# A change to a kernel

A Trainium2 kernel in raw Bass. Each change is traced through the code before it is run; then its result is given, and at the end why.

## The inputs

From the reference program:

~~~python
D_MODEL = 1024
BATCH = 1
SEQ = 256
DEPTH = 1
DEC_BATCH = 8
DEC_SEQ = 1
PAST_LEN = 1024
PAGE_SIZE = 128
CONV_WIDTH = D_MODEL // 4
CONV_K = 3
ATTN_HEAD_DIM = 64
ATTN_HEADS = (D_MODEL - CONV_WIDTH) // ATTN_HEAD_DIM
ATTN_WIDTH = ATTN_HEADS * ATTN_HEAD_DIM
D_MIX = CONV_WIDTH + ATTN_WIDTH
D_IN_PROJ = 3 * CONV_WIDTH + 3 * ATTN_WIDTH
DILATED_PATTERNS = ((128, 1), (512, 4), (2048, 16))
WINDOW_MAX = max(w for w, _ in DILATED_PATTERNS)
ATTN_SCALE = 1.0 / math.sqrt(ATTN_HEAD_DIM)
N_BUCKETS = 32
MAX_DISTANCE = WINDOW_MAX
MEM_TOKENS = 256
MEM_HEADS = 4
MEM_HEAD_DIM = D_MODEL // MEM_HEADS
MEM_WIDTH = MEM_HEADS * MEM_HEAD_DIM
MEM_SCALE = 1.0 / math.sqrt(MEM_HEAD_DIM)
N_EXPERTS = 32
TOP_K = 4
D_FF = D_MODEL
SWIGLU_LIMIT = 7.0
SWIGLU_ALPHA = 1.702
EXPERT_BLOCK = 128
LN_EPS = 1e-5
DEEPNORM_ALPHA = (2 * DEPTH) ** 0.25
DEEPNORM_BETA = (8 * DEPTH) ** -0.25
NEG_INF = -1e30
kernel_name = 'hymba_conv_dilated_attn_moe_decoder_step'
~~~

The reference program's inputs, by name, type and shape:

~~~text
x_prompt: float32 [1, 256, 1024]
x_sample: float32 [8, 1, 1024]
mem_prompt: float32 [1, 256, 1024]
cache_win_k: float32 [1, 8, 1024, 12, 64]
cache_win_v: float32 [1, 8, 1024, 12, 64]
state_conv: float32 [1, 8, 2, 256]
cache_mem_k: float32 [1, 8, 256, 4, 256]
cache_mem_v: float32 [1, 8, 256, 4, 256]
rel_bias_table: float32 [32, 12]
w_in: float32 [1, 1024, 3072]
w_conv: float32 [1, 3, 256]
w_out: float32 [1, 1024, 1024]
ln1_g: float32 [1, 1024]
ln1_b: float32 [1, 1024]
w_mem_q: float32 [1, 1024, 1024]
w_mem_k: float32 [1, 1024, 1024]
w_mem_v: float32 [1, 1024, 1024]
w_mem_o: float32 [1, 1024, 1024]
ln2_g: float32 [1, 1024]
ln2_b: float32 [1, 1024]
w_router: float32 [1, 1024, 32]
b_router: float32 [1, 32]
w_gate_up: float32 [1, 32, 1024, 2048]
b_gate_up: float32 [1, 32, 2048]
w_down: float32 [1, 32, 1024, 1024]
b_down: float32 [1, 32, 1024]
ln3_g: float32 [1, 1024]
ln3_b: float32 [1, 1024]
~~~

## The kernel

This version passes the check below. Parts that the changes do not touch are left out, as marked.

~~~python
import math
from contextlib import ExitStack
import numpy as np
import concourse.bass as bass
from concourse import mybir
F32 = mybir.dt.float32
BF16 = mybir.dt.bfloat16
F32R = mybir.dt.float32r
I32 = mybir.dt.int32
ALU = mybir.AluOpType
ACT = mybir.ActivationFunctionType
AX = mybir.AxisListType
P = 128
D = 1024
DC = D // P
NP_ = 256
NS = 8
T = NP_ + NS
TCH = [(0, P), (P, P), (2 * P, NS)]
CW = 256
H = 12
E = 64
AW = H * E
# ... lines 24 to 26 left out
MT = 256
NX = 32
# ... lines 29 to 35 left out
RING = 12
SHIFTS = 16
# ... lines 38 to 44 left out
GB0, GC0, HH0, Q0, K0, V0 = 0, 2, 4, 6, 12, 18
# ... lines 46 to 76 left out
        at[k] = (off, v.shape[1])
        off += v.shape[1]
    return np.concatenate(list(parts.values()), 1).astype(np.float32), at
# ... lines 80 to 86 stand in the diff
    s += [("wout", i) for i in range(4)] + [("wmq", i) for i in range(4)]
    for i in MEM_PAIRS:
        s += [("mqb", i), ("mk", 2 * i), ("mk", 2 * i + 1)]
    s += [("mv", b) for b in range(NS)] + [("wmo", i) for i in range(4)]
    return s
# ... lines 92 to 97 stand in the diff
ROUND = 4 * PER_EXPERT
def decoder_layer(nc, x_prompt, x_sample, mem_prompt, cache_win_k, cache_win_v, state_conv, cache_mem_k,
                  cache_mem_v, rel_bias_table, w_in, w_conv, w_out, ln1_g, ln1_b, w_mem_q, w_mem_k, w_mem_v,
                  w_mem_o, ln2_g, ln2_b, w_router, b_router, w_gate_up, b_gate_up, w_down, b_down, ln3_g,
                  ln3_b, const, y_prompt, y_sample, o_wk, o_wv, o_conv, o_mk, o_mv, o_sk, o_sv, o_sconv):
    ctx = ExitStack()
# ... lines 104 to 117 stand in the diff
        psf = ps[:, :, :].rearrange("p b n -> p (b n)")
        scratch_bias = nc.dram_tensor("scratch_bias", [H, SHIFTS, 384], F32, kind="Internal").ap()
        scratch_q = nc.dram_tensor("scratch_q", [NS, AW], F32, kind="Internal").ap()
        scratch_mq = nc.dram_tensor("scratch_mq", [NS, D], F32, kind="Internal").ap()
        scratch_self = nc.dram_tensor("scratch_self", [NS, H], F32, kind="Internal").ap()
        top = [0]
        def region(n):
            a = top[0]
            top[0] += n
            return a
        def view(a, *dims):
            n = int(np.prod(dims))
            v = arena[:, a:a + n] if a < ARENA else late[:, a - ARENA:a - ARENA + n]
            if len(dims) == 2:
                return v.rearrange("p (a b) -> p a b", a=dims[0])
            if len(dims) == 3:
                return v.rearrange("p (a b c) -> p a b c", a=dims[0], b=dims[1])
            return v
        a_const = region(NCONST)
        cst = view(a_const, NCONST)
        def con(name):
            a, n = CONST_AT[name]
            return cst[:, a:a + n]
        ident = con("ident")
# ... lines 142 to 150 left out
        xT = view(a_xT, DC, T)
        a_xh = region(3 * D)
        xh = view(a_xh, 3, D)
        a_bgu = region(2 * D)
        bgu3 = view(a_bgu, D).bitcast(BF16)
        xs3 = view(a_bgu + D, D // 2).bitcast(BF16)
        a_proj = region(24 * T)
        proj = view(a_proj, 24, T)
        mqT = view(a_proj + Q0 * T, DC, T)
        ks_nat = view(a_proj, AW)
        vs_nat = view(a_proj + AW, AW)
        knat = view(a_proj + V0 * T, 2, AW)
        a_mix = region(DC * T)
        mixT = view(a_mix, DC, T)
        a_memT = region(DC * MT)
        memT = view(a_memT, DC, MT)
        memkT = view(a_memT, DC, MT)
        memk_nat = view(a_xh, 2, D)
        qs_nat = view(a_xh + 2 * D, D)
        a_ss = region(200)
        ssc = view(a_ss, 200)
        assert top[0] <= ARENA, (top[0], ARENA)
# ... lines 173 to 195 stand in the diff
        par = tiny(6 + 4 * DC)
        wc = par[:, 0:6].rearrange("p (k c) -> p k c", k=3)
        gcol, bcol = ([par[:, 6 + DC * (2 * i + j):6 + DC * (2 * i + j) + DC] for i in range(2)] for j in range(2))
        par_rows = view(a_xh + D + 384, P)
# ... lines 200 to 204 left out
        tab = tiny(H)
        tab8 = tiny(NS * H)
# ... lines 207 to 211 left out
        dself = tiny(H)
# ... lines 213 to 237 left out
        lgt, gtm, eqm, cum, posm, gat, rex = (view(m2 + 96 * i, 3, NX) for i in (0, 1, 2, 3, 5, 6, 7))
        msk = view(m2 + 384, 48).bitcast(BF16).rearrange("p (t e) -> p t e", t=3)
        lgTs = view(m2 + 768, T)
        top8 = view(m2 + 768 + T, 3, 8)
# ... lines 242 to 249 stand in the diff
        s_ident = sem("s_ident")
        s_x0 = sem("s_x0")
        s_par = sem("s_par")
# ... lines 253 to 258 left out
        s_zero = sem("s_zero")
        s_xT = sem("s_xT")
        s_xT_out = sem("s_xT_out")
        s_mT = sem("s_mT")
        s_mT_out = sem("s_mT_out")
        s_xhi = sem("s_xhi")
        s_xlo = sem("s_xlo")
        s_whi = sem("s_whi")
        s_wlo = sem("s_wlo")
        s_wused = sem("s_wused")
        s_bgu = sem("s_bgu")
        s_bcut = sem("s_bcut")
        s_brest = sem("s_brest")
# ... lines 272 to 275 left out
        s_bt = sem("s_bt")
        s_bt_out = sem("s_bt_out")
        s_bscr = sem("s_bscr")
# ... lines 279 to 284 stand in the diff
        s_ka = sem("s_ka")
        s_mr = sem("s_mr")
        s_alpha = sem("s_alpha")
        s_first = sem("s_first")
        s_yz = sem("s_yz")
        s_spread = sem("s_spread")
        s_conv = sem("s_conv")
        s_sc = sem("s_sc")
        s_nm = sem("s_nm")
        s_ex = sem("s_ex")
        s_pn = sem("s_pn")
# ... lines 296 to 299 left out
        s_kq = sem("s_kq")
# ... lines 301 to 315 left out
        s_selfd = sem("s_selfd")
# ... lines 317 to 361 left out
        def loads(n):
            return {"wk": 3, "wv": 3, "qb": 0, "mqb": 0}.get(STREAM[n][0], 1)
        def landed_at(n):
            return 16 * sum(loads(m) for m in range(n % RING, n + 1, RING))
        LBASE = [16 * sum(loads(m) for m in range(s, NPRE, RING)) for s in range(RING)]
        def arrived(eng, key):
            n = AT[key]
            if key[0] in ("qb", "mqb"):
                if key[0] == "qb":
                    eng.wait_ge(s_spread, 16 * (key[1] + 1))
                else:
                    eng.wait_ge(s_mq[key[1]], 16)
                return
            eng.wait_ge(landed[n % RING], landed_at(n))
        def slot(key):
            return ring[:, AT[key] % RING, :]
        def quarters(key):
            return slot(key).rearrange("p (k n) -> p k n", k=4)
        def halves(key):
            return slot(key).rearrange("p (k n) -> p k n", k=2)
        DENSE = ["win"] * 6 + ["wmv"] * 2 + ["wmk"] * 2 + ["wout"] * 2 + ["wmq"] * 2 + ["wmo"] * 2
        GROUP0 = {w: DENSE.index(w) for w in ("win", "wmv", "wmk", "wout", "wmq", "wmo")}
        TILE0 = {"win": 0, "wmv": 24, "wmk": 28, "wout": 32, "wmq": 40, "wmo": 48}
        def reader_done(eng, n):
            what, i = STREAM[n]
            if what == "xp":
                eng.wait_ge(s_xT, DC)
# ... lines 389 to 395 stand in the diff
                else:
                    per = 2 if what in ("wmv", "wmk") else 4
                    eng.wait_ge(s_dn, TILE0[what] + per * (i // 2 + 1))
            elif what == "qb":
                eng.wait_ge(s_kq, 2 * i + 2)
            elif what == "wk":
                eng.wait_ge(s_kr, i + 1)
            elif what == "mqb":
                by_dve, by_pool = ([o.index(b) for b in (2 * i, 2 * i + 1) if b in o] for o in (BY_DVE, BY_POOL))
                if by_dve:
                    eng.wait_ge(s_kr2, max(by_dve) + 1)
                if by_pool:
                    eng.wait_ge(s_kq, NS + max(by_pool) + 1)
            elif what == "mk":
                if i in BY_ACT:
                    eng.wait_ge(s_ka, BY_ACT.index(i) + 1)
                else:
                    summed = BY_DVE + tuple(b for b in BY_POOL if b not in BY_ACT)
                    eng.wait_ge(s_kr2, summed.index(i) + 1)
            else:
                eng.wait_ge(s_sav, i // 4 + 1 + (2 if what == "mv" else 0))
        def expert_slot(m):
            m %= ESLOTS
            return extra[m] if m < 4 else ring[:, (NPRE + m - 4) % RING, :]
        def expert_landed(m):
            m %= ESLOTS
            return landed_extra[m] if m < 4 else landed[(NPRE + m - 4) % RING]
# ... lines 423 to 428 stand in the diff
            if p % 4 == 3:
                eng.wait_ge(s_dn, p + 1)
            else:
                eng.wait_ge(s_wused, 3 * (p // 4) + p % 4 + 1)
        WPIECES = 2 * 12
# ... lines 434 to 439 left out
        def _(sp):
            sp.dma_start(ident, const[:, 0:P]).then_inc(s_ident, 16)
            for j in range(2):
# ... lines 443 to 445 left out
                if j == 0:
                    sp.dma_start(xh[0:NS, 2, :], x_sample.rearrange("b s d -> (b s) d")).then_inc(s_ident, 16)
            sp.dma_start(cst[:, P:NCONST], const[:, P:NCONST]).then_inc(s_const, 16)
            sp.dma_start(tab[0:NX, :], rel_bias_table).then_inc(s_const, 16)
            sp.dma_start(xh[0:2 * NS, 0, 0:CW], state_conv[0].rearrange("b k c -> (b k) c")).then_inc(s_const, 16)
            for n, (what, i) in enumerate(STREAM):
# ... lines 452 to 465 left out
                elif what in ("wk", "wv"):
# ... lines 467 to 471 left out
                    sp.dma_start(two[:, 1, 0:AW], c[896:PAST]).then_inc(done, 16)
# ... lines 473 to 475 left out
            def item_load(e0, m):
                e, i = e0 + m // PER_EXPERT, m % PER_EXPERT
                dst, done = expert_slot(m), expert_landed(m)
                if i < 8:
                    src = gate_rows[bass.ds(e, 1), i * P:(i + 1) * P, :].rearrange("a p n -> (a p) n")
                    sp.dma_start(dst, src).then_inc(done, 16)
                else:
                    src = down_rows[bass.ds(e, 1), (i - 8) * 2 * P:(i - 7) * 2 * P, :].rearrange(
                        "a (k p) n -> p (a k) n", p=P)
                    sp.dma_start(dst.rearrange("p (k n) -> p k n", k=2), src).then_inc(done, 16)
# ... lines 486 to 524 left out
            for t in (LORDER[1], LORDER[0], LORDER[2]):
# ... lines 526 to 529 left out
                if t < 2:
                    sp.dma_start(yp[:, t, :], yo[:, t, :]).then_inc(s_yst, 16)
                else:
                    sp.dma_start(y_sample.rearrange("b s d -> (b s) d"), yo[0:NS, 2, :]).then_inc(s_yst, 16)
# ... lines 534 to 538 left out
        def _(pool):
            nc.gpsimd.memset(tab[NX:NX + 1, :], 1.0).then_inc(s_zero, 1)
            pool.wait_ge(s_zero, 1)
            nc.gpsimd.memset(xs3, 0.0).then_inc(s_xz, 1)
            pool.wait_ge(s_xz, 1)
            pool.wait_ge(s_const, 48)
            nc.gpsimd.tensor_copy(tab8[0:NX + 1, :].rearrange("p (b h) -> p b h", b=NS),
                                  tab[0:NX + 1, :].unsqueeze(1).broadcast_to((NX + 1, NS, H))).then_inc(s_zero, 1)
            pool.dma_start(par_rows[0:6, :], w_conv[0].rearrange("k (c p) -> (k c) p", p=P)).then_inc(s_par, 16)
            for i, v in enumerate((ln1_g, ln1_b, ln2_g, ln2_b)):
                pool.dma_start(par_rows[6 + DC * i:6 + DC * i + DC, :], v[0].rearrange("(c p) -> c p", p=P)).then_inc(
                    s_par, 16)
            with nc.allow_non_contiguous_dma(reason="one router bias per row"):
                pool.dma_start(brc[0:NX, :], b_router[0].rearrange("(e a) -> e a", a=1)).then_inc(s_par, 16)
            for i in range(3):
                pool.dma_start(bgu_f[NX * i:NX * i + NX, :], b_gate_up[0]).then_inc(s_bgu, 16)
            pool.dma_start(o_sconv[0, :, 0, :], state_conv[0, :, 1, :]).then_inc(s_stored, 16)
# ... lines 556 to 561 stand in the diff
                dst = ring[:, n % RING, 0:2 * width].rearrange("p (b n) -> p b n", b=2)
                pool.dma_start(dst, src[2 * i:2 * i + 2].unsqueeze(0).broadcast_to((P, 2, width))).then_inc(
                    done, 16)
            def products(kq, kk, width, b):
                arrived(pool, (kq, b // 2))
                arrived(pool, (kk, b))
                q = slot((kq, b // 2))[:, (b % 2) * width:(b % 2 + 1) * width]
                k = halves((kk, b))[:, :, 0:width]
                nc.gpsimd.tensor_tensor(k, k, q.unsqueeze(1).broadcast_to((P, 2, width)), ALU.mult).then_inc(
                    s_kq, 1)
# ... lines 572 to 582 stand in the diff
            pool.dma_start(rows(o_wk), knat).then_inc(s_kvst, 16)
            pool.dma_start(flat(o_sk), ks_nat[0:NS, :]).then_inc(s_kvst, 16)
            pool.dma_start(flat(o_sv), vs_nat[0:NS, :]).then_inc(s_kvst, 16)
# ... lines 586 to 591 left out
            pool.wait_ge(s_selfd, 1)
            pool.dma_start(scratch_self, dself[0:NS, :]).then_inc(s_selfw, 16)
# ... lines 594 to 596 left out
                    s_selfw, 16)
            mrows = lambda o: o[0, 0].rearrange("m h e -> m (h e)").rearrange("(k p) n -> p k n", p=P)
# ... lines 599 to 605 stand in the diff
                spread("mqb", scratch_mq, D, i, s_mq[i])
            for b in BY_POOL:
                products("mqb", "mk", D, b)
# ... lines 609 to 611 left out
            pool.dma_start(g3[:, 0, :], ln3_g.broadcast_to((P, D))).then_inc(s_g3, 16)
            pool.dma_start(g3[:, 1, :], ln3_b.broadcast_to((P, D))).then_inc(s_g3, 16)
            pool.wait_ge(s_yz, 1)
            pool.dma_start(yb[0:NX], b_down[0].rearrange("e (h n) -> e h n", h=2)).then_inc(s_first, 16)
            for t in range(2):
                pool.wait_ge(s_x2b, t + 1)
                nc.gpsimd.tensor_tensor(x3[:, t, 2, :], rest[:, t, :], x3[:, t, 1, :], ALU.subtract).then_inc(s_x3, 1)
# ... lines 619 to 621 left out
            nc.gpsimd.tensor_tensor(y1, y1, g3[:, 0, :], ALU.mult).then_inc(s_y1, 1)
            pool.wait_ge(s_y1, 1)
            nc.gpsimd.tensor_tensor(y1, y1, g3[:, 1, :], ALU.add).then_inc(s_y1, 1)
        @block.scalar
# ... lines 626 to 636 stand in the diff
            def high_part(p):
                if p >= WPIECES:
                    return
                if p % 2 == 0:
                    arrived(act, ("win", p // 2))
                if p >= 2:
                    piece_used(act, p - 2)
                nc.scalar.copy(w_hi[p % 2], win_piece(p)).then_inc(s_whi, 1)
            high_part(0)
            for g in range(6):
                for p in range(4 * g, 4 * g + 4):
                    high_part(p + 1)
# ... lines 649 to 664 stand in the diff
                parts = ((0, 256), (256, 512)) if wide_ else ((0, 128), (128, 384))
                for c, (a, z) in enumerate(parts):
                    src = ps[:, 4 + b, a:z] if wide_ else lg[:, b, a:z]
                    nc.scalar.activation(lg[:, b, a:z], src, ACT.Exp, bias=nm[:, b, c:c + 1],
                                         accum_out=sm[:, b, c:c + 1]).then_inc(s_ex, 1)
            def pt_out(h, n):
# ... lines 671 to 673 left out
                nc.scalar.copy(pt[:, h % 2, 0:n], ps[:, 6, 0:n]).then_inc(s_pt_out, 1)
            def av_out(h):
                act.wait_ge(s_av, h + 1)
                r = E * (h % 2)
                nc.scalar.copy(mixT[r:r + E, 2 + h // 2, 0:NP_], ps[r:r + E, 7, 0:NP_]).then_inc(s_av_out, 1)
            for step in range(H + 2):
# ... lines 680 to 686 left out
                if f is not None and f % 2 == 1:
                    g = f // 2
                    for m in range(2):
                        n = 24 + 2 * g + m
                        dst = (memv if g < 2 else memk_nat)[:, m, 512 * (g % 2):512 * (g % 2) + 512]
                        dense_out(n, dst, 512)
            def sample_exp(k, n, own_score):
# ... lines 694 to 696 left out
                if own_score:
                    nc.scalar.activation(es[0:n, 256:257], ssm[0:n, 0:1], ACT.Exp,
                                         bias=ssm[0:n, 2:3]).then_inc(s_sex, 1)
            def sample_av_out(k, width):
                for g in range(2):
                    act.wait_ge(s_sav, 2 * k + g + 1)
                    nc.scalar.copy(avs[:, g, 0:width], psf[:, 2048 + 1024 * g:2048 + 1024 * g + width]).then_inc(
                        s_sav_out, 1)
            def layer_norm(k):
                for t, (_, n) in enumerate(TCH):
# ... lines 707 to 709 left out
                    nc.scalar.activation(xh[0:n, t, :], psf[0:n, 512 * ROWB[t]:512 * ROWB[t] + D], ACT.Identity,
                                         bias=mv[0:n, t, 1:2], scale=rstd[0:n, t, 1:2]).then_inc(s_xh, 1)
# ... lines 712 to 757 left out
            for t, (_, n) in enumerate(TCH):
# ... lines 759 to 762 left out
                nc.scalar.copy(x3[:, t, 0, :] if t < 2 else xs3[0:n, :], psf[0:n, 512 * b:512 * b + D]).then_inc(
# ... lines 764 to 775 left out
            nc.scalar.copy(xTe, ps[:, 6:8, :].rearrange("p b (c n) -> p (b c) n", n=P)).then_inc(e_gx_out, 1)
            def pair(it, last=False):
                for a in range(2):
                    act.wait_ge(e_g2, 2 * it + (a + 1))
                    nc.scalar.activation(sg_, g2, ACT.Sigmoid, scale=1.702).then_inc(e_sig, 1)
                    if a == 1 and not last:
                        act.wait_ge(e_gx, it + 2)
                        nc.scalar.copy(xTe, ps[:, 6:8, :].rearrange("p b (c n) -> p (b c) n", n=P)).then_inc(
                            e_gx_out, 1)
                    act.wait_ge(e_at, 2 * it + (a + 2))
                    nc.scalar.copy(actT, ps[:, 2, :].rearrange("p (q n) -> p q n", q=4)).then_inc(e_at_out, 1)
                act.wait_ge(e_dn, 2 * it + 2)
                if last:
                    nc.scalar.copy(yb[:, 0, :], ps[:, 4, :]).then_inc(e_yb, 1)
                else:
                    nc.scalar.copy(yb, ps[:, 4:6, :]).then_inc(e_yb, 1)
# ... lines 792 to 796 left out
        def _(dve):
            own = [0]
            def link(ins):
                own[0] += 1
                ins.then_inc(dve_own, 1)
                dve.wait_ge(dve_own, own[0])
            dve.wait_ge(s_const, 48)
            def low_parts(p0, p1):
                for p in range(p0, p1):
# ... lines 806 to 825 stand in the diff
            nc.vector.tensor_copy(bself[0:NS * H, :], ps[0:NS * H, 5, 32:33]).then_inc(s_bt_out, 1)
# ... lines 827 to 856 stand in the diff
                    link(nc.vector.scalar_tensor_tensor(o, u[:, c, 0:NP_ - back], wc[:, tap, c:c + 1], o,
                                                        ALU.mult, ALU.add))
# ... lines 859 to 890 stand in the diff
                nc.vector.tensor_scalar(nm[:, b, :], mx[:, b, :], -1.0, None, ALU.mult).then_inc(s_nm, 1)
            def head_norm(h, parts):
                b = h % 2
                dve.wait_ge(s_ex, 2 * h + 2)
                link(nc.vector.reciprocal(rs[:, b, :], sm[:, b, :]))
                for c, (a, z) in enumerate(parts):
                    ins = nc.vector.tensor_scalar(lg[:, b, a:z], lg[:, b, a:z], rs[:, b, c:c + 1], None, ALU.mult)
                    ins.then_inc(s_pn, 1)
            def key_sums(kk, width, heads, b, n_products, done):
                dve.wait_ge(s_kq, n_products)
                n = width // heads
# ... lines 902 to 907 stand in the diff
                for c in range(2):
                    for h in range(MH):
                        k = halves(("mk", b))[:, c, MT * h:MT * h + MT]
                        q = slot(("mqb", b // 2))[:, (b % 2) * D + MT * h:(b % 2) * D + MT * h + MT]
                        to = (c * NS + b) * MH + h
                        ins = nc.vector.tensor_tensor_reduce(k, k, q, 1.0, 0.0, ALU.mult, ALU.add,
                                                             ssc[:, to:to + 1])
                ins.then_inc(s_kr2, 1)
# ... lines 916 to 922 stand in the diff
            for c in range(DC):
                dve.wait_ge(s_mkT, c + 1)
                nc.vector.tensor_copy(memkT[:, c, :], ps[:, 4 + c % 4, 0:MT]).then_inc(s_mkT_out, 1)
            def sample_softmax(k, heads):
# ... lines 927 to 935 left out
                nc.vector.tensor_scalar(ssm[0:n, 2:3], ssm[0:n, 1:2], -1.0, None, ALU.mult).then_inc(s_snm, 1)
# ... lines 937 to 941 left out
                nc.vector.tensor_scalar(es[0:n, 0:w], es[0:n, 0:w], ssm[0:n, 4:5], None, ALU.mult).then_inc(s_spn, 1)
# ... lines 943 to 946 left out
                if k == 0:
                    nc.vector.tensor_tensor(selfw[0:NS, 0:n], ps[0:NS, 6, 0:n], con("own")[0:NS, :],
                                            ALU.mult).then_inc(s_spT_out, 1)
                nc.vector.tensor_copy(pts[:, :, 0:n], ps[:, 5, 0:2 * n].rearrange("p (c n) -> p c n", c=2)).then_inc(
                    s_spT_out, 1)
            def sample_pick(k):
                for g in range(2):
# ... lines 954 to 956 left out
                    for c in range(HP if k == 0 else DC):
# ... lines 958 to 963 left out
                        else:
                            nc.vector.tensor_copy(mixT[:, c, c0:c0 + 4], lanes[:, c // 2, :]).then_inc(s_sat_out, 1)
            def residual(n0):
                for n in range(n0, n0 + DC):
                    dve.wait_ge(s_dn, n + 1)
                    x = xT[:, n - n0, :]
                    nc.vector.scalar_tensor_tensor(x, x, ALPHA, ps[:, n % 4, 0:T], ALU.mult, ALU.add).then_inc(
# ... lines 971 to 1132 left out
            nc.vector.tensor_tensor(gat, rex, wide(rsum.unsqueeze(2)), ALU.mult).then_inc(s_rt_out, 1)
# ... lines 1134 to 1136 left out
            nc.vector.tensor_scalar(xT, xT, ALPHA, None, ALU.mult).then_inc(s_alpha, 1)
            dve.wait_ge(s_rt, 4)
            for half in range(2):
                nc.vector.tensor_copy(SelT[0:NX, half, :], ps[0:NX, 3, 0:T]).then_inc(s_rt_out, 1)
# ... lines 1141 to 1145 left out
            def swiglu(k):
                dve.wait_ge(e_u2, k + 2)
                nc.vector.scalar_tensor_tensor(u2, u2, 1.0, g2, ALU.add, ALU.mult).then_inc(e_mul, 1)
# ... lines 1149 to 1151 left out
                nc.vector.tensor_tensor(act_, u2, sg_, ALU.mult).then_inc(e_act, 1)
            def add_scattered(n):
                dve.wait_ge(e_y_out, DC * n + 1)
                for c in range(DC):
                    dve.wait_ge(e_y, DC * n + (c + 1))
                    nc.vector.tensor_tensor(xT[:, c, :], xT[:, c, :], ps[:, 2 + c % 2, 0:T], ALU.add).then_inc(
# ... lines 1158 to 1162 left out
            with dve.Fori(0, pairs) as it:
# ... lines 1164 to 1167 left out
                nc.vector.tensor_copy(SelT[:, 0, :], ps[:, 3, 0:T]).then_inc(e_st_out, 1)
                nc.vector.tensor_copy(SelT[0:64, 1, :], ps[64:P, 3, 0:T]).then_inc(e_st_out, 1)
                nc.vector.tensor_copy(SelT[64:P, 1, :], ps[0:64, 3, 0:T]).then_inc(e_st_out, 1)
# ... lines 1171 to 1182 left out
        def _(pe):
            mm = nc.tensor.matmul
            tp = nc.tensor.transpose
            pe.wait_ge(s_ident, 32)
            x2 = halves(("xp", 0))
# ... lines 1188 to 1220 stand in the diff
            def dense_half(what, i, tiles):
                arrived(pe, (what, i))
# ... lines 1223 to 1225 left out
                for j in range(count):
# ... lines 1227 to 1230 left out
                    for k in range(4):
                        kk = 4 * (i % 2) + k
# ... lines 1233 to 1237 left out
            def columns(x):
                return [(lambda n: ps[:, n % 4, 0:T],
                         lambda w, k, kk, j=j: w[:, k, P * j:P * j + P],
                         lambda w, k, kk: x[:, kk, :]) for j in range(4)]
            def token_rows(x):
                return [(lambda n: ps[:, n % 4, :],
                         lambda w, k, kk, m=m: x[:, kk, P * m:P * m + P],
                         lambda w, k, kk: w[:, k, :]) for m in range(2)]
            def win_half(i):
                for p in (2 * i, 2 * i + 1):
                    pe.wait_ge(s_wlo, p + 1)
                    for j in range(4):
                        n = 4 * (i // 2) + j
                        if p % 4 == 0 and n >= 4:
                            pe.wait_ge(s_dn_out, n - 3)
# ... lines 1253 to 1261 stand in the diff
                    if p % 4 < 3:
                        ins.then_inc(s_wused, 1)
# ... lines 1264 to 1273 stand in the diff
            for i in range(6, 12):
# ... lines 1275 to 1281 stand in the diff
            for k, (src, t) in enumerate([(V0, 0), (V0, 1), (V0, 2), (K0, 0), (K0, 1), (K0, 2)]):
                turn(k + 1, proj[:, src:src + HP, :], TCH[t][0], TCH[t][1], HP)
            def scores(h):
# ... lines 1285 to 1290 left out
                mm(ps[:, b, P:3 * P], q[:, P:2 * P], k[:, 0:2 * P], start=True, stop=True).then_inc(s_sc, 1)
# ... lines 1292 to 1298 left out
            def values(h):
# ... lines 1300 to 1303 left out
                v = vnat[:, :, E * h:E * h + E]
                mm(ps[r:r + E, 7, 0:P], v[:, 0, :], pt[:, h % 2, 0:P], start=True, stop=True)
# ... lines 1306 to 1312 stand in the diff
                if 1 <= step <= H:
                    probs_turned(step - 1)
                if step >= 2:
                    values(step - 2)
                f = FILL.get(step)
# ... lines 1318 to 1328 left out
            def sample_attention(k, heads, vv, width):
# ... lines 1330 to 1350 left out
                for g in range(2):
                    terms = [0, 1, 2] if k == 0 else [0, 1]
# ... lines 1353 to 1404 left out
            turn(7, mqT, NP_, NS, DC)
            for h in range(H, H + MH + 2):
                j = h - H
                if j < MH:
# ... lines 1409 to 1415 stand in the diff
                                     memkT[:, 2 * j + ec, :], start=(ec == 0), stop=(ec == 1))
                    ins.then_inc(s_sc, 1)
# ... lines 1418 to 1616 left out
~~~

## The check

Each version is built for the chip and then run in the instruction-level simulator with its race detector on. The run must end, and the outputs must be finite and agree with the reference within bounds. A version can fail by a data race, a semaphore race, a deadlock, NaN or inf, wrong values, a read of memory that it has not written, or a refusal by the build. The simulator fills memory that was never written with NaN and refuses most reads of bytes that still belong to an earlier tile. The race detector takes semaphore waits and drains, with what follows from them, as order. Queue order serves between TensorE's matmuls and transposes, except in the row-tile case below; on another engine it does not order a compute instruction's write after an earlier compute instruction's read, whatever the distance. It also counts as data races, when nothing orders them, two engines on one PSUM bank and 32-partition quadrant, reads included; two matmuls from different row tiles of one tiling mode into one bank and quadrant; and two Pool instructions in which different Q7 cores both read or both write the same 16 partitions, the cores being counted from each operand's start partition. A wait on an engine's compute instruction covers its earlier compute instructions. Most reads of SBUF or PSUM bytes last written under another tensor's name are refused, padding included.

## Change 1, to the kernel above

~~~diff
--- before.py
+++ after.py
@@ -80,7 +80,7 @@
 CONST, CONST_AT = constants()
 NCONST = CONST.shape[1]
 def stream():
-    s = [("xp", 0), ("mp", 0)] + [("win", i) for i in range(12)]
+    s = [("xp", 0)] + [("win", i) for i in range(4)] + [("mp", 0)] + [("win", i) for i in range(4, 12)]
     for i in range(4):
         s += [("qb", i), ("wk", 2 * i), ("wk", 2 * i + 1), ("wmv", i)]
     s += [("wmk", i) for i in range(4)] + [("wv", b) for b in range(NS)]
@@ -92,6 +92,7 @@
 STREAM = stream()
 AT = {key: n for n, key in enumerate(STREAM)}
 NPRE = len(STREAM)
+NATB = (4, 4, 6, 0, 2, 4, 6, 4)
 FILL = {1: 0, 2: 1, 4: 2, 5: 3, 7: 4, 8: 5, 10: 6, 11: 7}
 PER_EXPERT = 12
 ESLOTS = 16
@@ -104,14 +105,17 @@
     with ctx:
         def sem(name):
             return ctx.enter_context(nc.semaphore(name))
+        with ExitStack() as split:
+            ring_split = split.enter_context(nc.sbuf_tensor("ring_split", [P, RING, 2048], F32R))
         ring = ctx.enter_context(nc.sbuf_tensor("ring", [P, RING, 2048], F32))
-        LATE = 2 * AW + H * 256 + 2 * D + 2 * 512 + 2 * 512
+        EARLY = 2 * DC * T + 2 * 1024
+        SPLIT_HEADS = 3
+        LATE = EARLY + (H - SPLIT_HEADS) * 256 + 128
         ARENA = 28590 - LATE
         arena = ctx.enter_context(nc.sbuf_tensor("arena", [P, ARENA], F32))
         with ExitStack() as early:
             x_split = early.enter_context(nc.sbuf_tensor("x_split", [P, 2, DC, T], F32R))
-            w_split = early.enter_context(nc.sbuf_tensor("w_split", [P, 2, 2, 1024], F32R))
-        assert 2 * DC * T + 4 * 1024 <= LATE
+            w_split = early.enter_context(nc.sbuf_tensor("w_split", [P, 2, 1024], F32R))
         late = ctx.enter_context(nc.sbuf_tensor("late", [P, LATE], F32))
         nswi = ctx.enter_context(nc.sbuf_tensor("nswi", [1, 4], I32))
         ps = ctx.enter_context(nc.psum_tensor("ps", [P, 8, 512], F32))
@@ -173,23 +177,25 @@
         top[0] = ARENA
         a_vnat = region(2 * AW)
         vnat = view(a_vnat, 2, AW)
-        a_bias = region(H * 256)
-        bias = view(a_bias, H, 256)
         a_memv = region(2 * D)
         memv = view(a_memv, 2, D)
         a_lg = region(2 * 512)
         lg = view(a_lg, 2, 512)
         a_pt = region(2 * 512)
         pt = view(a_pt, 2, 512)
-        assert top[0] == ARENA + LATE
+        a_tail = region(3 * D)
+        assert top[0] == ARENA + LATE and a_tail <= ARENA + EARLY
+        bias_parts = (view(a_mix + 4 * T, SPLIT_HEADS, 256), view(ARENA + EARLY, H - SPLIT_HEADS, 256))
+        def bias_of(h):
+            return bias_parts[0][:, h, :] if h < SPLIT_HEADS else bias_parts[1][:, h - SPLIT_HEADS, :]
         x_hi, x_lo = ([x_split[:, i, c, :] for c in range(DC)] for i in range(2))
-        w_hi, w_lo = ([w_split[:, b, i, :] for b in range(2)] for i in range(2))
-        bgu_f = view(a_mix, 2 * D)
+        w_hi = [w_split[:, b, :] for b in range(2)]
+        bgu_f = view(a_proj + K0 * T, 2 * D)
         b_row = view(a_xh + D, 384)
-        es = view(a_bias, 264)
-        pts = view(a_bias + 264, 2, 128)
-        selfw = view(a_bias + 264 + 256, 128)
-        avs = view(a_bias + 264 + 384, 2, D)
+        es = view(a_tail, 264)
+        pts = view(a_tail + 264, 2, 128)
+        selfw = view(a_tail + 264 + 256, 128)
+        avs = view(a_tail + 264 + 384, 2, D)
         stT = tiny(2 * 16).rearrange("p (c n) -> p c n", c=2)
         us = tiny(2 * NS).rearrange("p (c b) -> p c b", c=2)
         ul = tiny(2 * 2).rearrange("p (c k) -> p c k", c=2)
@@ -242,8 +248,8 @@
         left, rsum = (view(m2 + 792 + T + 3 * i, 3) for i in range(2))
         cmax, over, lim4 = view(m2 + 798 + T, 1), view(m2 + 799 + T, 1), view(m2 + 800 + T, 4)
         assert 804 + T <= 2 * AW
-        extra = [view(a, 2048) for a in (a_memT, a_memv, a_lg, a_bias + D)]
-        yo = view(a_bias, 3, D)
+        extra = [view(a, 2048) for a in (a_memT, a_memv, a_lg, a_tail + D)]
+        yo = view(a_tail, 3, D)
         landed = [sem(f"landed{s}") for s in range(RING)]
         landed_extra = [sem(f"landed_extra{i}") for i in range(4)]
         s_const = sem("s_const")
@@ -279,6 +285,7 @@
         s_bias = sem("s_bias")
         s_nat = sem("s_nat")
         s_nat_out = sem("s_nat_out")
+        s_nat_act = sem("s_nat_act")
         s_qscr = sem("s_qscr")
         s_mq = [sem(f"s_mq{i}") for i in range(4)]
         s_kr2 = sem("s_kr2")
@@ -389,7 +396,7 @@
             elif what == "mp":
                 eng.wait_ge(s_mT, DC)
             elif what == "win":
-                eng.wait_ge(s_wlo, 2 * i + 2)
+                piece_used(eng, 2 * i + 1)
             elif what in GROUP0:
                 if i % 2 == 0:
                     eng.wait_ge(s_half, GROUP0[what] + i // 2 + 1 - GROUP0["wmv"])
@@ -423,6 +430,8 @@
         def item_arrived(eng, r, m):
             base = 0 if m % ESLOTS < 4 else LBASE[(NPRE + m % ESLOTS - 4) % RING]
             eng.wait_ge(expert_landed(m), 48 * r + (16 * (m // ESLOTS) + 16 + base))
+        def w_lo(p):
+            return ring_split[:, AT[("win", p // 2)] % RING, 1024 * (p % 2):1024 * (p % 2) + 1024]
         def win_piece(p):
             return slot(("win", p // 2))[:, 1024 * (p % 2):1024 * (p % 2) + 1024]
         def piece_used(eng, p):
@@ -556,6 +565,12 @@
             pool.wait_ge(s_bt_out, 1)
             pool.dma_start(scratch_bias, b_row[0:H, :].unsqueeze(1).broadcast_to((H, SHIFTS, 384))).then_inc(
                 s_bscr, 16)
+            pool.wait_ge(s_bscr, 16)
+            for j in range(P // SHIFTS):
+                for i, (h0, h1) in enumerate(((0, SPLIT_HEADS), (SPLIT_HEADS, H))):
+                    diagonals = bass.AP(scratch_bias.tensor, P - 1 - SHIFTS * j + SHIFTS * 384 * h0,
+                                        [[383, SHIFTS], [SHIFTS * 384, h1 - h0], [1, 256]])
+                    pool.dma_start(bias_parts[i][SHIFTS * j:SHIFTS * j + SHIFTS], diagonals).then_inc(s_bias, 16)
             def spread(kind, src, width, i, done):
                 n = AT[(kind, i)]
                 reader_done(pool, n - RING)
@@ -572,11 +587,10 @@
             pool.wait_ge(s_nat_out, 1)
             pool.dma_start(scratch_q, qs_nat[0:NS, 0:AW]).then_inc(s_qscr, 16)
             pool.wait_ge(s_qscr, 16)
-            for b in range(NS):
-                if b % 2 == 0:
-                    spread("qb", scratch_q, AW, b // 2, s_spread)
-                products("qb", "wk", AW, b)
-            pool.wait_ge(s_nat_out, 7)
+            for i in range(NS // 2):
+                spread("qb", scratch_q, AW, i, s_spread)
+            pool.wait_ge(s_nat_out, 4)
+            pool.wait_ge(s_nat_act, 3)
             rows = lambda o: o[0, 0].rearrange("s h e -> s (h e)").rearrange("(k p) n -> p k n", p=P)
             flat = lambda o: o[0, :, 0].rearrange("b h e -> b (h e)")
             pool.dma_start(rows(o_wv), vnat).then_inc(s_kvst, 16)
@@ -599,7 +613,7 @@
             pool.wait_ge(s_dn_out, 32)
             pool.dma_start(mrows(o_mv), memv).then_inc(s_mst, 16)
             pool.dma_start(mrows(o_mk), memk_nat).then_inc(s_mst, 16)
-            pool.wait_ge(s_nat_out, 8)
+            pool.wait_ge(s_nat_out, 5)
             pool.dma_start(scratch_mq, qs_nat[0:NS, :]).then_inc(s_qscr, 16)
             pool.wait_ge(s_qscr, 32)
             for i in MEM_PAIRS:
@@ -626,11 +640,7 @@
         def _(act):
             for c in range(DC):
                 act.wait_ge(s_xT, c + 1)
-                nc.scalar.copy(xT[:, c, :], ps[:, c % 4, 0:T]).then_inc(s_xT_out, 1)
-                act.wait_ge(s_xT_out, c + 1)
-                nc.scalar.copy(x_hi[c], xT[:, c, :]).then_inc(s_xhi, 1)
-            act.wait_ge(s_bgu, 48)
-            nc.scalar.copy(bgu3[0:2 * NX, :], bgu_f[0:2 * NX, :]).then_inc(s_bcut, 1)
+                nc.scalar.copy(x_hi[c], ps[:, c, 0:T]).then_inc(s_xhi, 1)
             def dense_out(n, dst, width, scale=1.0):
                 act.wait_ge(s_dn, n + 1)
                 nc.scalar.activation(dst, ps[:, n % 4, 0:width], ACT.Copy, scale=scale).then_inc(s_dn_out, 1)
@@ -649,16 +659,17 @@
                 for n in range(4 * g, 4 * g + 4):
                     dense_out(n, proj[:, n, :], T, 0.125 if Q0 <= n < K0 else 1.0)
                 if g == 0:
+                    act.wait_ge(s_bgu, 48)
+                    nc.scalar.copy(bgu3[0:2 * NX, :], bgu_f[0:2 * NX, :]).then_inc(s_bcut, 1)
+                if g == 1:
                     act.wait_ge(s_brest, 1)
                     nc.scalar.copy(bgu3[0:NX, :], bgu_f[0:NX, :]).then_inc(s_bcut, 1)
-                if g == 1:
+                if g == 2:
                     act.wait_ge(s_brest, 2)
                     nc.scalar.copy(bgu3[0:3 * NX, :], bgu_f[0:3 * NX, :]).then_inc(s_bgu3, 1)
-            act.wait_ge(s_bscr, 16)
-            for j in range(P // SHIFTS):
-                diagonals = bass.AP(scratch_bias.tensor, P - 1 - SHIFTS * j,
-                                    [[383, SHIFTS], [SHIFTS * 384, H], [1, 256]])
-                act.dma_start(bias[SHIFTS * j:SHIFTS * j + SHIFTS], diagonals).then_inc(s_bias, 16)
+            for k, dst, n in ((2, vnat[:, 1, :], P), (4, knat[:, 0, :], P), (6, ks_nat[0:NS, :], NS)):
+                act.wait_ge(s_nat, k + 1)
+                nc.scalar.copy(dst, psf[0:n, 512 * NATB[k]:512 * NATB[k] + AW]).then_inc(s_nat_act, 1)
             def expo(h, wide_):
                 act.wait_ge(s_nm, h + 1)
                 b = h % 2
@@ -806,20 +817,13 @@
                     if p % 2 == 0:
                         arrived(dve, ("win", p // 2))
                     dve.wait_ge(s_whi, p + 1)
-                    if p >= 2:
-                        piece_used(dve, p - 2)
-                    nc.vector.tensor_tensor(w_lo[p % 2], win_piece(p), w_hi[p % 2].bitcast(F32),
+                    nc.vector.tensor_tensor(w_lo(p), win_piece(p), w_hi[p % 2].bitcast(F32),
                                             ALU.subtract).then_inc(s_wlo, 1)
             for c in range(DC):
                 dve.wait_ge(s_xhi, c + 1)
-                nc.vector.tensor_tensor(x_lo[c], xT[:, c, :], x_hi[c].bitcast(F32), ALU.subtract).then_inc(s_xlo, 1)
-            for c in range(DC):
-                dve.wait_ge(s_mT, c + 1)
-                nc.vector.tensor_copy(memT[:, c, :], ps[:, 4 + c % 4, 0:MT]).then_inc(s_mT_out, 1)
-            dve.wait_ge(s_bcut, 1)
-            nc.vector.tensor_tensor(bgu_f[0:2 * NX, :], bgu_f[0:2 * NX, :], bgu3[0:2 * NX, :],
-                                    ALU.subtract).then_inc(s_brest, 1)
-            low_parts(0, 2)
+                nc.vector.tensor_copy(xT[:, c, :], ps[:, c, 0:T]).then_inc(s_xT_out, 1)
+                nc.vector.tensor_tensor(x_lo[c], ps[:, c, 0:T], x_hi[c].bitcast(F32), ALU.subtract).then_inc(s_xlo, 1)
+            low_parts(0, 4)
             dve.wait_ge(s_bt, 1)
             nc.vector.tensor_copy(b_row[0:H, :], ps[0:H, 4, 0:384]).then_inc(s_bt_out, 1)
             nc.vector.tensor_copy(bsm, ps[:, 5, 0:2 * H].rearrange("p (c h) -> p c h", c=2)).then_inc(s_bt_out, 1)
@@ -827,30 +831,38 @@
             nc.vector.tensor_copy(stT, ps[:, 6, 0:32].rearrange("p (c n) -> p c n", c=2)).then_inc(s_bt_out, 1)
             nc.vector.tensor_copy(par, ps[:, 6, 32:32 + 6 + 4 * DC]).then_inc(s_bt_out, 1)
             def rows_out(k, dst, n, width):
-                b = (4, 4, 6, 4, 6, 4, 6)[k] if k < 7 else 4
+                b = NATB[k]
                 dve.wait_ge(s_nat, k + 1)
                 nc.vector.tensor_copy(dst, psf[0:n, 512 * b:512 * b + width]).then_inc(s_nat_out, 1)
-            low_parts(2, 6)
+            low_parts(4, 6)
+            dve.wait_ge(s_bcut, 1)
+            nc.vector.tensor_tensor(bgu_f[0:2 * NX, :], bgu_f[0:2 * NX, :], bgu3[0:2 * NX, :],
+                                    ALU.subtract).then_inc(s_brest, 1)
+            low_parts(6, 9)
+            for c in range(DC):
+                dve.wait_ge(s_mT, c + 1)
+                nc.vector.tensor_copy(memT[:, c, :], ps[:, 4 + c % 4, 0:MT]).then_inc(s_mT_out, 1)
+                if c == 3:
+                    low_parts(9, 10)
+            low_parts(10, 11)
             dve.wait_ge(s_bcut, 2)
-            nc.vector.tensor_tensor(bgu_f[0:NX, :], bgu_f[0:NX, :], bgu3[0:NX, :],
-                                    ALU.subtract).then_inc(s_brest, 1)
+            nc.vector.tensor_tensor(bgu_f[0:NX, :], bgu_f[0:NX, :], bgu3[0:NX, :], ALU.subtract).then_inc(s_brest, 1)
+            low_parts(11, 12)
             link(nc.vector.tensor_tensor(one3[0:3 * NX, :], ident[0:3 * NX, 0:NX], ident[0:3 * NX, NX:2 * NX],
                                          ALU.add))
             link(nc.vector.tensor_tensor(one3[0:3 * NX, :], one3[0:3 * NX, :], ident[0:3 * NX, 2 * NX:3 * NX],
                                          ALU.add))
-            low_parts(6, 16)
-            rows_out(0, qs_nat[0:NS, 0:AW], NS, AW)
-            low_parts(16, 18)
             dve.wait_ge(s_dn_out, 6)
             dve.wait_ge(s_par, 16 * 6)
             dve.wait_ge(s_bt_out, 5)
             u = proj[:, GC0:GC0 + 2, :]
             link(nc.vector.tensor_tensor(u, u, proj[:, HH0:HH0 + 2, :], ALU.mult))
+            low_parts(12, 13)
             nc.vector.tensor_copy(us, u[:, :, NP_:T]).then_inc(s_conv, 1)
             nc.vector.tensor_copy(ul, u[:, :, NP_ - 2:NP_]).then_inc(s_conv, 1)
-            link(nc.vector.tensor_scalar(mixT[:, 0, :], u[:, 0, :], wc[:, 2, 0:1], None, ALU.mult))
-            low_parts(18, 19)
-            link(nc.vector.tensor_scalar(mixT[:, 1, :], u[:, 1, :], wc[:, 2, 1:2], None, ALU.mult))
+            for c in range(2):
+                link(nc.vector.tensor_scalar(mixT[:, c, :], u[:, c, :], wc[:, 2, c:c + 1], None, ALU.mult))
+                low_parts(13 + c, 14 + c)
             for tap, back in ((1, 1), (0, 2)):
                 for c in range(2):
                     o = mixT[:, c, back:NP_]
@@ -859,32 +871,33 @@
                     o = mixT[:, c, NP_:T]
                     st = stT[:, c, :].rearrange("p (b k) -> p k b", k=2)[:, tap, :]
                     link(nc.vector.scalar_tensor_tensor(o, st, wc[:, tap, c:c + 1], o, ALU.mult, ALU.add))
-                low_parts(20 - tap, 21 - tap)
+                    p = 15 + 2 * (1 - tap) + c
+                    low_parts(p, p + 1)
+            rows_out(0, qs_nat[0:NS, 0:AW], NS, AW)
+            low_parts(19, 20)
             link(nc.vector.tensor_tensor(mixT[:, 0:2, :], mixT[:, 0:2, :], proj[:, GB0:GB0 + 2, :], ALU.mult))
-            low_parts(21, WPIECES)
+            low_parts(20, WPIECES)
+            rows_out(1, vnat[:, 0, :], P, AW)
+            rows_out(3, vs_nat[0:NS, :], NS, AW)
+            rows_out(5, knat[:, 1, :], P, AW)
             nc.vector.tensor_copy(beforeb, con("before")).then_inc(s_low, 1)
             nc.vector.tensor_copy(onesb, con("ones")).then_inc(s_low, 1)
-            rows_out(1, vnat[:, 0, :], P, AW)
-            rows_out(2, vnat[:, 1, :], P, AW)
-            rows_out(3, vs_nat[0:NS, :], NS, AW)
-            rows_out(4, knat[:, 0, :], P, AW)
-            rows_out(5, knat[:, 1, :], P, AW)
-            rows_out(6, ks_nat[0:NS, :], NS, AW)
-            dve.wait_ge(s_nat_out, 7)
-            dve.wait_ge(s_qscr, 16)
-            q_s = qs_nat[0:NS, 0:AW]
-            link(nc.vector.tensor_tensor(q_s, q_s, ks_nat[0:NS, :], ALU.mult))
-            nc.vector.tensor_reduce(dself[0:NS, :], q_s.rearrange("p (h e) -> p h e", h=H), AX.X, ALU.add).then_inc(
-                s_selfd, 1)
+            def own_scores():
+                dve.wait_ge(s_nat_act, 3)
+                dve.wait_ge(s_qscr, 16)
+                q_s = qs_nat[0:NS, 0:AW]
+                link(nc.vector.tensor_tensor(q_s, q_s, ks_nat[0:NS, :], ALU.mult))
+                nc.vector.tensor_reduce(dself[0:NS, :], q_s.rearrange("p (h e) -> p h e", h=H), AX.X,
+                                        ALU.add).then_inc(s_selfd, 1)
             def head_max(h):
                 b = h % 2
                 dve.wait_ge(s_sc, h + 1)
                 if h == 0:
-                    dve.wait_ge(s_bias, 16 * (P // SHIFTS))
+                    dve.wait_ge(s_bias, 32 * (P // SHIFTS))
                 if h >= 2:
                     dve.wait_ge(s_pt, h - 1)
                 for c, (a, z, w) in enumerate(((0, 128, 128), (128, 384, 0))):
-                    nc.vector.tensor_tensor_reduce(lg[:, b, a:z], ps[:, 4 + b, a:z], bias[:, h, w:256], 1.0, -3e38,
+                    nc.vector.tensor_tensor_reduce(lg[:, b, a:z], ps[:, 4 + b, a:z], bias_of(h)[:, w:256], 1.0, -3e38,
                                                    ALU.add, ALU.max, mx[:, b, c:c + 1]).then_inc(dve_own, 1)
                     own[0] += 1
                 dve.wait_ge(dve_own, own[0])
@@ -902,6 +915,12 @@
                 src = halves((kk, b))[:, :, 0:width].rearrange("p c (h e) -> p c h e", e=n)
                 dst = ssc[:, 0:2 * NS * heads].rearrange("p (c b h) -> p c b h", c=2, b=NS)[:, :, b, :]
                 nc.vector.tensor_reduce(dst, src, AX.X, ALU.add).then_inc(done, 1)
+            def key_products(b):
+                arrived(dve, ("qb", b // 2))
+                arrived(dve, ("wk", b))
+                q = slot(("qb", b // 2))[:, (b % 2) * AW:(b % 2 + 1) * AW]
+                k = halves(("wk", b))[:, :, 0:AW]
+                nc.vector.tensor_tensor(k, k, q.unsqueeze(1).broadcast_to((P, 2, AW)), ALU.mult).then_inc(s_kq, 1)
             def key_scores(b):
                 arrived(dve, ("mqb", b // 2))
                 arrived(dve, ("mk", b))
@@ -916,7 +935,10 @@
             for step in range(H + 1):
                 if step < H:
                     head_max(step)
+                if step == 1:
+                    own_scores()
                 if 2 <= step < 2 + NS:
+                    key_products(step - 2)
                     key_sums("wk", AW, H, step - 2, step - 1, s_kr)
                 if step < H:
                     head_norm(step, ((0, 128), (128, 384)))
@@ -1188,33 +1210,33 @@
             for c in range(DC):
                 if c % 4 == 0:
                     pe.wait_ge(landed[0] if c else s_x0, 16)
-                if c >= 4:
-                    pe.wait_ge(s_xT_out, c - 3)
                 cols = slice(P * c, P * c + P)
-                tp(ps[:, c % 4, 0:P], x2[:, 0, cols], ident)
-                tp(ps[:, c % 4, P:2 * P], x2[:, 1, cols], ident)
-                tp(ps[:, c % 4, NP_:T], xh[0:NS, 2, cols], ident[0:NS, 0:NS]).then_inc(s_xT, 1)
-            arrived(pe, ("mp", 0))
-            m2_ = halves(("mp", 0))
-            for c in range(DC):
-                if c >= 4:
-                    pe.wait_ge(s_mT_out, c - 3)
-                tp(ps[:, 4 + c % 4, 0:P], m2_[:, 0, P * c:P * c + P], ident)
-                tp(ps[:, 4 + c % 4, P:2 * P], m2_[:, 1, P * c:P * c + P], ident).then_inc(s_mT, 1)
-            pe.wait_ge(s_mT_out, DC)
-            pe.wait_ge(s_const, 48)
-            pe.wait_ge(s_zero, 2)
-            oh = con("oh")[0:NX + 1, :]
-            tb = tab[0:NX + 1, :]
-            mm(ps[0:H, 4, 0:384], tb, oh[:, 0:384], start=True, stop=True)
-            for c in range(2):
-                mm(ps[:, 5, c * H:(c + 1) * H], oh[:, 384 + c * P:384 + (c + 1) * P], tb, start=True, stop=True)
-            mm(ps[0:NS * H, 5, 32:33], tab8[0:NX + 1, :], oh[:, 640:641], start=True, stop=True)
-            for c in range(2):
-                tp(ps[:, 6, 16 * c:16 * c + 16], xh[0:2 * NS, 0, P * c:P * c + P], ident[0:2 * NS, 0:2 * NS])
-            pe.wait_ge(s_par, 16 * 6)
-            n_par = 6 + 4 * DC
-            tp(ps[:, 6, 32:32 + n_par], par_rows[0:n_par, :], ident[0:n_par, 0:n_par]).then_inc(s_bt, 1)
+                tp(ps[:, c, 0:P], x2[:, 0, cols], ident)
+                tp(ps[:, c, P:2 * P], x2[:, 1, cols], ident)
+                tp(ps[:, c, NP_:T], xh[0:NS, 2, cols], ident[0:NS, 0:NS]).then_inc(s_xT, 1)
+            def turn_memory():
+                arrived(pe, ("mp", 0))
+                pe.wait_ge(s_bt_out, 5)
+                m2_ = halves(("mp", 0))
+                for c in range(DC):
+                    if c >= 4:
+                        pe.wait_ge(s_mT_out, c - 3)
+                    tp(ps[:, 4 + c % 4, 0:P], m2_[:, 0, P * c:P * c + P], ident)
+                    tp(ps[:, 4 + c % 4, P:2 * P], m2_[:, 1, P * c:P * c + P], ident).then_inc(s_mT, 1)
+            def small_turns():
+                pe.wait_ge(s_const, 48)
+                pe.wait_ge(s_zero, 2)
+                oh = con("oh")[0:NX + 1, :]
+                tb = tab[0:NX + 1, :]
+                mm(ps[0:H, 4, 0:384], tb, oh[:, 0:384], start=True, stop=True)
+                for c in range(2):
+                    mm(ps[:, 5, c * H:(c + 1) * H], oh[:, 384 + c * P:384 + (c + 1) * P], tb, start=True, stop=True)
+                mm(ps[0:NS * H, 5, 32:33], tab8[0:NX + 1, :], oh[:, 640:641], start=True, stop=True)
+                for c in range(2):
+                    tp(ps[:, 6, 16 * c:16 * c + 16], xh[0:2 * NS, 0, P * c:P * c + P], ident[0:2 * NS, 0:2 * NS])
+                pe.wait_ge(s_par, 16 * 6)
+                n_par = 6 + 4 * DC
+                tp(ps[:, 6, 32:32 + n_par], par_rows[0:n_par, :], ident[0:n_par, 0:n_par]).then_inc(s_bt, 1)
             def stay_awake(n, out):
                 for _ in range(n):
                     mm(out, ident, ident, start=True, stop=True)
@@ -1253,9 +1275,9 @@
                         for k in range(2):
                             kk = 2 * (p % 4) + k
                             cols = slice(512 * k + P * j, 512 * k + P * j + P)
-                            terms = ((w_hi, x_hi), (w_hi, x_lo), (w_lo, x_hi))
+                            terms = ((w_hi[p % 2], x_hi), (w_hi[p % 2], x_lo), (w_lo(p), x_hi))
                             for m, (w, x) in enumerate(terms):
-                                ins = mm(ps[:, n % 4, 0:T], w[p % 2][:, cols], x[kk],
+                                ins = mm(ps[:, n % 4, 0:T], w[:, cols], x[kk],
                                          start=(kk == 0 and m == 0), stop=(kk == 7 and m == 2))
                         if p % 4 == 3:
                             ins.then_inc(s_dn, 1)
@@ -1264,10 +1286,16 @@
             pe.wait_ge(s_xlo, DC)
             for i in range(6):
                 win_half(i)
+                if i == 1:
+                    small_turns()
+                if i == 3:
+                    turn_memory()
             def turn(k, src, col, n, chunks):
-                b = (4, 4, 6, 4, 6, 4, 6)[k] if k < 7 else 4
-                if k in (3, 4, 5, 6):
-                    pe.wait_ge(s_nat_out, k - 1)
+                b = NATB[k]
+                if k == 5:
+                    pe.wait_ge(s_nat_out, 2)
+                if k == 6:
+                    pe.wait_ge(s_nat_act, 1)
                 for c in range(chunks):
                     ins = tp(psf[0:n, 512 * b + P * c:512 * b + P * c + P], src[:, c, col:col + n], ident)
                 ins.then_inc(s_nat, 1)
@@ -1275,7 +1303,7 @@
                 win_half(i)
                 if i == 6:
                     pe.wait_ge(s_dn_out, 12)
-                    pe.wait_ge(s_bt_out, 5)
+                    pe.wait_ge(s_mT_out, DC)
                     turn(0, proj[:, Q0:K0, :], NP_, NS, HP)
             pe.wait_ge(s_dn_out, 24)
             pe.wait_ge(s_nat_out, 1)
@@ -1306,7 +1334,8 @@
                 mm(ps[r:r + E, 7, P:NP_], v[:, 0, :], pt[:, h % 2, P:NP_], start=True, stop=False)
                 mm(ps[r:r + E, 7, P:NP_], v[:, 1, :], pt[:, h % 2, NP_:NP_ + P], start=False,
                    stop=True).then_inc(s_av, 1)
-            pe.wait_ge(s_nat_out, 7)
+            pe.wait_ge(s_nat_out, 4)
+            pe.wait_ge(s_nat_act, 3)
             for step in range(H + 2):
                 if step < H:
                     scores(step)
@@ -1409,7 +1438,7 @@
                     if j >= 2:
                         pe.wait_ge(s_ex, 2 * h - 2)
                     if j == 0:
-                        pe.wait_ge(s_nat_out, 8)
+                        pe.wait_ge(s_nat_out, 5)
                     for qc in range(2):
                         for ec in range(2):
                             ins = mm(ps[:, 4 + h % 2, MT * qc:MT * qc + MT], mqT[:, 2 * j + ec, P * qc:P * qc + P],
~~~

### Trace

1. Hunks in order.
 - `stream()`: `mp` moves behind `win` 3.
 - `NATB` added.
 - Allocation: `ring_split` under `ring`, `w_split` halved, `LATE` recomputed.
 - Views: `bias` split between `mixT` and `late`; `bgu_f` moves to `proj`; `es`, `pts`, `selfw`, `avs`, `extra[3]`, `yo` move to `a_tail`.
 - `s_nat_act` added; `reader_done("win")` waits on `piece_used`; `w_lo(p)` lies in the ring slot.
 - Pool issues the bias DMAs, loses the `wk` products, and has new `s_nat_out` counts.
 - ACT: `x_hi` straight from PSUM, bias cuts later, three row copies.
 - DVE: `xT`, `x_lo` from PSUM, reordered `low_parts`, `own_scores`, `key_products`.
 - PE: eight banks for the x transposes, `small_turns`, `turn_memory`, new `turn` waits.

2. Space. EARLY = 2·8·264 + 2048 = 6272. LATE = 6272 + 9·256 + 128 = 8704. The old sum 1536+3072+2048+1024+1024 is also 8704. `ring_split` and `ring` have equal size, so the total is unchanged. `a_tail` sits at 1536+2048+1024+1024 = 5632 and ends at 8704; 5632 <= 6272 holds the assert.

3. Do the bias DMAs hit live bytes? Part 1 starts at late offset 6272, just past `x_split` (4224) plus `w_split` (2048), and ends at 8576. Part 0 is mix offset 1056..1824, chunks 4 to 6; `bgu_f` has left that region and the conv writes only chunks 0 and 1. Sixteen DMAs give 256 = `32 * (P // SHIFTS)`. The source offset `SHIFTS * 384 * h0` picks the right head. `av_out(4)` overwrites chunk 4 only after `s_av` 5, which hangs on head 4's `s_pn`, later on DVE than the reads for heads 0 to 2. Ordered.

4. In-place `w_lo`. Piece p reads `win_piece(p)` under `ring` and writes exactly those 1024 columns under `ring_split`. ACT's read is ordered by `dve.wait_ge(s_whi, p + 1)`, and PE reads under `ring_split` after `s_wlo` p+1. The slot's next load waits `piece_used(eng, 2 * i + 1)`: for win 0, `s_wused` 2; for win 1, `s_dn` 4. Both come from the last matmuls on the slot. `w_hi` reuse keeps `piece_used(act, p - 2)`, and PE's `s_wlo` wait covers the DVE read. No stale name is read.

5. X transposes. Each c has its own bank. ACT reads after `s_xT`, DVE after `s_xhi` c+1, so they never share a bank at once. PE rewrites banks only after `pe.wait_ge(s_xlo, DC)`, which covers the earlier `xT` copies and, through them, ACT.

6. `bgu_f` occupies proj 3168..5216, chunks 12 onward. Does ACT's last read race ACT's own `dense_out(12)`? Queue order does not serve there. However `high_part(13)`..`high_part(16)` come after the `s_bgu3` copy; `low_parts` wait on their `s_whi`, PE on `s_wlo` 16, and `dense_out(12)` waits `s_dn` 13, given after piece 15. The chain closes the hazard. The cut chain bcut 1, brest 1, bcut 2, brest 2, bgu3 alternates ACT and DVE with waits each time.

7. Progress in the window.
 - DVE does pieces 0..3, then waits `s_bt`; PE gives it after `win_half(1)`.
 - DVE does 4, 5, waits bcut 1 (ACT after group 0, needing `s_dn` 4), then does 6..8. Piece 8 needs `high_part(8)`, hence piece 6.
 - PE enters `turn_memory` after piece 7, with `s_bt_out` 5 met. Its turn c=4 needs `s_mT_out` 1, which DVE gives.
 - Piece 9 needs `piece_used` 7, i.e. `s_dn` 8, already there. Piece 11 waits bcut 2, after ACT group 1.
 - The later pieces run 12, 13, 14, then 15+2(1-tap)+c = 15..18, then 19, 20..23. All 24 appear once, in order. No cycle.

8. Turns. Banks by k: 4-5, 4-5, 6-7, 0-1, 2-3, 4-5, 6-7. Turn 0 waits `s_mT_out` 8; turn 1 waits `s_nat_out` 1; turns 3 and 4 follow `s_dn_out` 24; turn 5 waits `s_nat_out` 2 (row copy 1); turn 6 waits `s_nat_act` 1 (copy 2). DVE order 0, 1, 3, 5 makes `s_nat_out` 4, and turn 7 makes 5, matching the new waits. `ks_nat` covers conv inputs in proj 0..768; turn 6 follows piece 23, whose `s_wlo` follows the conv on DVE. `knat` covers V chunks only after turns 1 to 3.

9. `qb`: indices 14, 18, 22, 26. Spread 3 waits for the reader of n = 14, `s_kq` 2, from DVE `key_products` at steps 2 and 3. Could Pool, parked there, starve DVE? The `s_bias` and `s_qscr` DMAs were issued before, and PE's head loop starts on `s_nat_out` 4 and `s_nat_act` 3. SP's `wk` 6 (n = 27) waits `s_kr` 1 from step 2. `wmk` 0 (n = 30) waits `s_kq` 4, step 5, and is used at step 7. `key_sums` waits `s_kq` step-1, ordering it behind its product. `qb` 3 is wanted only at step 8. It runs.

10. `s_kq` now has two incrementing engines. Pool's products follow `s_nat_out` 5, a DVE instruction after all eight `key_products`, so increments 1..8 are DVE's and later ones Pool's. No mixed meeting.

11. `own_scores` multiplies `qs_nat` in place: `s_qscr` 16 covers the store from it, `s_nat_act` 3 covers `ks_nat`. ACT's `memk_nat` overwrites `b_row`; ACT no longer waits `s_bscr`, but Pool waits it before the bias DMAs, and `s_bias` reaches ACT through `s_nm` before step 8.

12. `a_tail` views. `es`, `pts` and most of `selfw` now lie over `w_split` bytes (4224..6272), where they used to lie over bytes that the bias load had filled. Is padding read, such as `pts` columns 96..127? The visible writes cover `es[0:n, 0:256]`, column 256 and `pts[:, :, 0:n]`; PE's reading lines (in 1330 to 1350 and 1353 to 1404) are left out. The printed code shows no read past n. `selfw` and `avs` overlap the split bias only after the last head's use, through `s_nm`, PE and DVE waits.

13. Forecast. Every printed hazard closes. The riskiest new access is ACT's `dense_out(12)` over `bgu_f`, closed through `dve.wait_ge(s_whi, p + 1)` and `s_wlo`. What remains is possible padding reads in the `a_tail` views. The likely result is a pass.

Verdict before the run: it passes the check (chance of passing: 69 in 100).

### Result

The version failed with a semaphore race.

~~~text
SemaphoreRace: DVE (I-1906) waits for semaphore $161 s_spread >= 16, which can be met by Pool (I-1204) (incremented it to 16) and also by Pool (I-1208) (incremented it to 48): on hardware the wait may pass after either.
~~~

## Trying a fix

DVE's wait for `s_spread` >= 16 can be met by Pool's first spread (raising it to 16) or its third (raising it to 48). Both waits and increments come from the `qb` rows: `key_products` calls `arrived(dve, ("qb", b // 2))`, while Pool issues four DMAs that each add 16. Before the change, Pool's `products` waited for each spread before issuing the next; the new `for i in range(NS // 2)` loop removed that wait. Spreads 0 to 2 only wait for `win` readers, so all three can be in flight and part-counts can mix. Spread 3 has `s_kq` 2 before it. A repair must order each increment after those counted before it. One Pool wait in the loop serves every consumer without more semaphores. `s_mq` is already one per spread, and `s_bias` is awaited at its full 256.

~~~diff
--- before.py
+++ after.py
@@ -590,4 +590,5 @@
             for i in range(NS // 2):
                 spread("qb", scratch_q, AW, i, s_spread)
+                pool.wait_ge(s_spread, 16 * (i + 1))
             pool.wait_ge(s_nat_out, 4)
             pool.wait_ge(s_nat_act, 3)
~~~

Each spread is issued only after the earlier ones have landed in full, so DVE's waits for 16, 32, 48 and 64 each have one meaning. Pool's new waits depend only on DMAs already issued, so they add no cycle; spread 3 still needs only `s_kq` 2, reached from the first spread. Space and counts are unchanged. The remaining risk is a later fault hidden by this one, likely around the moved `a_tail` views, whose readers are partly left out. Chance of passing: 80 in 100.

The patched version passed the check.

The pass confirms the cause and that no later fault stops this version; no chip ran it. The patch cures the fault but adds more order than needed: it gives up the overlap of spreads 0 to 2 that the change had introduced, which a semaphore per spread would keep. Its fourth wait, after spread 3, guards no later increment of `s_spread` and only holds back what Pool does after it, its stores first. The try said that a repair must order each increment after those counted before it; that is too strict, since an increment that a wait did not count is also safe when it is ordered after that wait, and separate semaphores remove the meeting altogether.

## Why change 1 failed

The rule that decides the case stands in the Trainium skill's DMA page: up to 16 engines finish a DMA independently, and with two DMAs in flight on one semaphore a wait can pass before the earlier one has landed, seen on trn2 as stale partitions. A chip could thus multiply by stale `qb` data (not run).

The trace in hindsight. Step 9 fell short. Its account of progress holds, but it treated the spreads only as a question of progress ("It runs") and never asked which increments can meet DVE's `16 * (key[1] + 1)`. Step 10 made exactly that test for `s_kq`, but not for `s_spread`. The hunk showed the removed `products` call next to the new loop.

Step 13 built on that gap: "Every printed hazard closes" is false, because this wait and the DMAs that meet it are printed, and the risk it named lay elsewhere. Step 12 rested on unprinted lines for padding; the patched version's pass settles that only in the simulator.

To carry over. When a change issues several DMAs back to back on one semaphore, or removes a consumer whose wait kept them one at a time, check that no later DMA's increments can meet an earlier wait; otherwise give each its own semaphore, let the issuing engine wait for each before the next, or order the later DMA after the consumer's wait.
